# A change to a kernel

A Trainium2 kernel in raw Bass. Each change is traced through the code before it is run; then its result is given, and at the end why.

## The inputs

From the reference program:

~~~python
D_MODEL = 1024
BATCH = 1
SEQ = 1024
DEPTH = 1
DEC_BATCH = 8
DEC_SEQ = 1
PAST_LEN = 8192
PAGE_SIZE = 128
H_RET = 8
DK_RET = 64
DV_RET = 64
RET_WIDTH = H_RET * DV_RET
RET_CHUNK = 128
RET_ROPE_BASE = 10000.0
H_ATT = 8
HD_ATT = 64
ATT_WIDTH = H_ATT * HD_ATT
ATT_ROPE_THETA = 500000.0
ROT_DIMS = HD_ATT // 4
DILATIONS = ((128, 1), (512, 4), (2048, 16))
WINDOW_MAX = 2048
Q_BLOCK = 128
MIX_WIDTH = RET_WIDTH + ATT_WIDTH
PROJ_WIDTH = 4 * RET_WIDTH + 3 * ATT_WIDTH
PROJ_SPLITS = (RET_WIDTH, 2 * RET_WIDTH, 3 * RET_WIDTH, 4 * RET_WIDTH,
               4 * RET_WIDTH + ATT_WIDTH, 4 * RET_WIDTH + 2 * ATT_WIDTH)
D_FF = 2816
CONV_W = 3
PLE_DIM = 256
LN_EPS = 1e-5
ALPHA = (2 * DEPTH) ** 0.25
BETA = (8 * DEPTH) ** -0.25
kernel_name = "hymba_retnet_dilated_convffn_step"
_drawn_inputs = setup_inputs
def setup_inputs(seed: int = 0) -> dict:
    key = jax.random.key(seed)
    ks = jax.random.split(key, 22)
    f32 = jnp.float32
    win_buf = min(WINDOW_MAX, PAST_LEN)
    two_f = 2 * D_FF
    def nrm(k, shape, scale):
        return jax.random.normal(k, shape, f32) * scale
    return {
        'x_prompt': nrm(ks[0], (BATCH, SEQ, D_MODEL), 1.0),
        'x_sample': nrm(ks[1], (DEC_BATCH, DEC_SEQ, D_MODEL), 1.0),
        'cache_k_win': nrm(ks[2], (DEPTH, DEC_BATCH, win_buf, H_ATT, HD_ATT), 1.0),
        'cache_v_win': nrm(ks[3], (DEPTH, DEC_BATCH, win_buf, H_ATT, HD_ATT), 1.0),
        'state_ret': nrm(ks[4], (DEPTH, DEC_BATCH, H_RET, DK_RET, DV_RET), 0.5),
        'state_conv': nrm(ks[5], (DEPTH, DEC_BATCH, CONV_W - 1, two_f), 1.0),
        'p_prompt': nrm(ks[6], (DEPTH, BATCH, SEQ, PLE_DIM), 1.0),
        'p_sample': nrm(ks[7], (DEPTH, DEC_BATCH, DEC_SEQ, PLE_DIM), 1.0),
        'ln_in_g': 1.0 + nrm(ks[8], (D_MODEL,), 0.02),
        'ln_in_b': nrm(ks[9], (D_MODEL,), 0.02),
        'w_in': nrm(ks[10], (DEPTH, D_MODEL, PROJ_WIDTH), D_MODEL ** -0.5),
        'w_out': nrm(ks[11], (DEPTH, MIX_WIDTH, D_MODEL), BETA * MIX_WIDTH ** -0.5),
        'ln1_g': 1.0 + nrm(ks[12], (DEPTH, D_MODEL), 0.02),
        'ln1_b': nrm(ks[13], (DEPTH, D_MODEL), 0.02),
        'w_up': nrm(ks[14], (DEPTH, D_MODEL, two_f), D_MODEL ** -0.5),
        'conv_w': nrm(ks[15], (DEPTH, CONV_W, two_f), CONV_W ** -0.5),
        'conv_b': nrm(ks[16], (DEPTH, two_f), 0.02),
        'w_down': nrm(ks[17], (DEPTH, D_FF, D_MODEL), BETA * D_FF ** -0.5),
        'w_ple_gate': nrm(ks[18], (DEPTH, D_MODEL, D_MODEL), D_MODEL ** -0.5),
        'w_ple_proj': nrm(ks[19], (DEPTH, PLE_DIM, D_MODEL), BETA * PLE_DIM ** -0.5),
        'ln2_g': 1.0 + nrm(ks[20], (DEPTH, D_MODEL), 0.02),
        'ln2_b': nrm(ks[21], (DEPTH, D_MODEL), 0.02),
    }
def setup_inputs(seed=0):
    import zlib
    import numpy as np
    out = dict(_drawn_inputs(seed))
    spreads = {}
    factors = {'ln1_g': 2.824, 'ln1_b': 2.692, 'conv_b': 6.469, 'ln2_g': 2.943, 'ln2_b': 2.748}
    for name, (base, spread) in spreads.items():
        noise = np.random.default_rng([zlib.crc32(name.encode()), seed]).standard_normal(out[name].shape)
        drawn = base * np.exp(spread * noise) if base else spread * noise
        out[name] = __import__('jax').numpy.asarray(drawn.astype(out[name].dtype))
    for name, factor in factors.items():
        out[name] = (out[name] * factor).astype(out[name].dtype)
    return out
~~~

## The kernel

This version passes the check below. Parts that the changes do not touch are left out, as marked.

~~~python
from contextlib import ExitStack
import numpy as np
import concourse.bass as bass
from concourse import mybir
F32 = mybir.dt.float32
F16 = mybir.dt.float16
ALU = mybir.AluOpType
ACT = mybir.ActivationFunctionType
AX_X = mybir.AxisListType.X
ds = bass.ds
P = 128
D = 1024
SEQ = 1024
NB = 8
NT = SEQ // P
KD = D // P
H = 8
E = 64
HP = H // 2
HW = H * E
# ... lines 21 to 32 left out
BASE = 4
PASSES = ((0, 0), (0, 1), (1, 0))
def build(nc, x_prompt, x_sample, cache_k, cache_v, state_ret, state_conv, p_prompt, p_sample,
          ln_in_g, ln_in_b, w_in, w_out, ln1_g, ln1_b, w_up, conv_w, conv_b, w_down,
          w_ple_gate, w_ple_proj, ln2_g, ln2_b,
          c_ident, c_rope_ret, c_rope_att, c_decay, c_gq, c_kdec, c_gchunk, c_mask, c_gsample, c_own, c_sum,
          y_prompt, y_sample, kwin_p, vwin_p, ret_p, conv_p, kwin_s, vwin_s, ret_s, conv_s, debug=None):
    outer = ExitStack()
    with outer:
# ... lines 42 to 44 left out
        own, before = [], []
# ... lines 46 to 81 left out
        scratch = nc.dram_tensor("scratch", (7, NB, HW), F32, kind="Internal").ap()
# ... lines 83 to 85 left out
        w_in_v = w_in.rearrange("a (k p) (j h n) -> p (a k) j h n", p=P, j=7, n=P)
        proj = outer.enter_context(ExitStack())
        STG = sb(proj, "STG", [P, 2, 2, 512])
# ... lines 89 to 92 left out
        GQ = sb(tables, "R_GQ", [P, HP, P])
        KDEC = sb(tables, "R_KDEC", [P, HW])
        GCH = sb(tables, "R_GCH", [P, HP])
        with ExitStack() as st:
# ... lines 97 to 103 left out
            (const_in, stats_done, aggr_done, var_ready, rstd_ready, xn_ready, gained,
             h_ready, h_copied, turned, hi_ready, lo_ready, w_free, whi, tab_in) = sems(
                "const_in stats_done aggr_done var_ready rstd_ready xn_ready gained "
                    "h_ready h_copied turned hi_ready lo_ready w_free whi tab_in")
# ... lines 108 to 112 left out
            w_in_s = sems("w_in_s0 w_in_s1")
            with nc.Block() as block:
                @block.sync
                def _(sp):
                    sp.sem_inc(w_free, 2)
# ... lines 118 to 121 left out
                    def load_w(c):
                        sp.wait_ge(w_free, BASE + c + 1)
                        for k in range(2):
                            sp.dma_start(STG[:, c % 2, k].rearrange("p (j n) -> p j n", j=4),
                                         w_in_v[:, 2 * c + k, 0:4, 0, :]).then_inc(w_in_s[c % 2], 16)
# ... lines 127 to 131 left out
                    load_w(0)
                    load_w(1)
# ... lines 134 to 138 left out
                    load_w(2)
                    load_w(3)
# ... lines 141 to 149 left out
                def _(dve):
# ... lines 151 to 172 left out
                    def split(c):
                        dve.wait_ge(whi, BASE + c + 1)
                        nc.vector.scalar_tensor_tensor(WS[:, 0, 1, 2 * c:2 * c + 2], STG[:, c % 2], S_W,
                                                       WS[:, 0, 0, 2 * c:2 * c + 2], ALU.mult, ALU.subtract).then_inc(w_free, 1)
# ... lines 177 to 248 left out
                def _(act):
# ... lines 250 to 256 left out
                    def split(c):
                        act.wait_ge(w_in_s[c % 2], BASE + 32 * (c // 2) + 32)
                        nc.scalar.activation(WS[:, 0, 0, 2 * c:2 * c + 2], STG[:, c % 2], ACT.Copy,
# ... lines 260 to 277 left out
        with ExitStack() as st:
            STATE = sb(st, "STATE", [P, HP, P])
# ... lines 280 to 298 left out
            (z_ready, z_turned, v_ready, halves, rotated, qkt_ready, qg_ready, kg_ready, scored, sd_ready,
             out_ready, stats, stats_seen, aggr, var_ready, rstd_ready, state_ready, normed, r_ready, r_turned, rhi,
             rlo, pe_go, zs_out, w_free, whi, state_zero) = sems(
                "z_ready z_turned v_ready halves rotated qkt_ready qg_ready kg_ready scored sd_ready "
                    "out_ready stats stats_seen aggr var_ready rstd_ready state_ready normed r_ready r_turned rhi "
                    "rlo pe_go zs_out w_free whi state_zero")
            w_in_s = sems("w_in_s0 w_in_s1")
            def steps(body):
                def run(eng):
                    with eng.Fori(0, HP - 1) as p:
                        body(eng, p, False)
                    body(eng, HP - 1, True)
                return run
            def staggered(body):
                def run(eng):
                    body(eng, 0, "first")
                    with eng.Fori(1, HP - 1) as p:
                        body(eng, p, "middle")
                    body(eng, HP - 1, "last")
                    body(eng, HP, "after")
# ... lines 319 to 327 left out
            with nc.Block() as block:
                @block.sync
                def _(sp):
                    sp.sem_inc(w_free, 2)
                    def body(sp, p, last):
                        for c in range(4):
                            sp.wait_ge(w_free, BASE + 4 * p + c + 1)
                            for k in range(2):
                                if last:
                                    sp.dma_start(STG[:, c % 2, k, 0:384].rearrange("p (j n) -> p j n", j=3),
                                                 w_in_v[:, 2 * c + k, 4:7, 0, :]).then_inc(w_in_s[c % 2], 16)
                                else:
                                    sp.dma_start(STG[:, c % 2, k].rearrange("p (j n) -> p j n", j=4),
                                                 w_in_v[:, 2 * c + k, 0:4, p + 1, :]).then_inc(w_in_s[c % 2], 16)
                        sp.wait_ge(rotated, BASE + 18 * p + 18)
                        sp.wait_ge(v_ready, BASE + 9 * p + 9)
                        sp.dma_start(scratch[0:4, :, ds(p * P, P)].rearrange("j b n -> b j n"),
                                     ZS[:NB].rearrange("b (j n) -> b j n", j=4)).then_inc(zs_out, 16)
                    steps(body)(sp)
                    sp.wait_ge(state_ready, BASE + HP * NT)
# ... lines 348 to 350 left out
                    sp.wait_ge(zs_out, BASE + 16 * HP + 32)
                    clear_before(sp)
                @block.tensor
                def _(pe):
                    def body(pe, p, kind):
                        slot = p % 2
                        for s in range(nsteps(kind)):
                            if kind != "after":
                                n = P if s < NT else NB
                                if s == 0:
                                    pe.wait_ge(w_free, BASE + 4 * p + 2)
# ... lines 362 to 374 left out
                            if t is not None:
                                pe.wait_ge(rotated, BASE + 18 * q + 2 * t + 2)
# ... lines 377 to 381 left out
                            if t is not None:
                                pe.wait_ge(qkt_ready, BASE + 8 * q + t + 1)
                                pe.wait_ge(sd_ready, BASE + 8 * q + t)
                                for h in range(2):
                                    r = slice(h * E, (h + 1) * E)
# ... lines 387 to 410 left out
                def _(act):
                    def body(act, p, kind):
                        cols = 384 if kind == "last" else 512
                        for s in range(nsteps(kind)):
# ... lines 415 to 437 left out
                            if s in (1, 3, 5, 7) and kind != "after":
                                c = s // 2
                                act.wait_ge(w_in_s[c % 2], BASE + 64 * p + 32 * (c // 2) + 32)
                                if c == 0:
                                    act.wait_ge(z_ready, BASE + 9 * p)
                                nc.scalar.activation(WS[:, (p + 1) % 2, 0, 2 * c:2 * c + 2, 0:cols], STG[:, c % 2, :, 0:cols],
# ... lines 444 to 446 left out
                def _(dve):
                    nc.vector.memset(STATE[:], 0.0).then_inc(state_zero, 1)
                    dve.wait_ge(state_zero, BASE + 1)
                    def turn_pairs(p, s, n, out):
                        dve.wait_ge(z_ready, BASE + 9 * p + s + 1)
                        dve.wait_ge(rotated, BASE + 18 * p + 2 * s)
# ... lines 453 to 459 left out
                        nc.vector.tensor_tensor(o[:, :, 0], c[:, :, 0], d[:, :, 1], ALU.subtract).then_inc(rotated, 1)
                        nc.vector.tensor_tensor(o[:, :, 1], c[:, :, 1], d[:, :, 0], ALU.add).then_inc(rotated, 1)
                    def body(dve, p, kind):
                        cols = 384 if kind == "last" else 512
                        for s in range(nsteps(kind)):
# ... lines 465 to 473 left out
                            if t is not None:
                                dve.wait_ge(out_ready, BASE + 8 * q + t - 3)
                                dve.wait_ge(qkt_ready, BASE + 8 * q + t + 1)
                                dve.wait_ge(rotated, BASE + 18 * q + 2 * t + 2)
# ... lines 478 to 487 left out
                            if t is not None:
                                dve.wait_ge(out_ready, BASE + 8 * q + t + 1)
                                for h in range(2):
                                    r = slice(h * E, (h + 1) * E)
# ... lines 492 to 507 left out
                                                               MT[:, 0, qu, u * P:(u + 1) * P], ALU.mult, ALU.subtract).then_inc(rlo, 1)
                            if s in (1, 3, 5, 7) and kind != "after":
                                c = s // 2
                                dve.wait_ge(whi, BASE + 4 * p + c + 1)
                                nc.vector.scalar_tensor_tensor(WS[:, (p + 1) % 2, 1, 2 * c:2 * c + 2, 0:cols], STG[:, c % 2, :, 0:cols],
                                                               S_W, WS[:, (p + 1) % 2, 0, 2 * c:2 * c + 2, 0:cols],
                                                               ALU.mult, ALU.subtract).then_inc(w_free, 1)
                            if t is not None:
                                dve.wait_ge(rstd_ready, BASE + 8 * q + t + 1)
                                for h in range(2):
                                    nc.vector.tensor_scalar(RN[:, h * E:(h + 1) * E], OB[:, h * E:(h + 1) * E], MV[:, h, 0:1],
                                                            RSTD[:, h:h + 1], ALU.subtract, ALU.mult).then_inc(normed, 1)
                                dve.wait_ge(normed, BASE + 16 * q + 2 * t + 2)
                                dve.wait_ge(r_turned, BASE + 8 * q + t - 1)
                                nc.vector.tensor_tensor(R[:, t % 2], RN[:], G[:, t], ALU.mult).then_inc(r_ready, 1)
                    staggered(body)(dve)
                @block.gpsimd
                def _(pool):
                    count_from_base(pool)
                    with pool.Fori(0, HP * NT) as n:
                        pool.wait_ge(var_ready, BASE + n + 1)
                        nc.gpsimd.tensor_tensor(RSTD[:], VE[:], EPSC[:], ALU.pow).then_inc(rstd_ready, 1)
        tables.close()
        end_stage()
        stage[0] = "attention"
        with ExitStack() as st:
            NG = HP * (NT + 1)
            NA = HP * NT
            LS, LP = 2, 5
            S_P = 1024.0
            ROPE = sb(st, "ROPE", [P, NT + 1, 2, E // 8])
            MASK = sb(st, "MASK", [P, SEQ])
            T1 = sb(st, "T1", [P, 64])
            T2 = sb(st, "T2", [P, 64])
            QKV = sb(st, "QKV", [P, 4, 384])
            QK16 = sb(st, "QK16", [P, 2, 2, 256], F16)
            QKT = sb(st, "QKT", [P, 2, NT, 4, P], F16)
            V16 = (WS[:, 0, :, :, 384:512], sb(st, "V16", [P, 2, NT, P], F16))
            PR = sb(st, "PR", [P, 3, SEQ])
            P16 = sb(st, "P16", [P, 4, 2 * SEQ], F16)
            PRT = sb(st, "PRT", [P, 4, 2 * NT, P], F16)
            MX = sb(st, "MX", [P, 4])
            NMX = sb(st, "NMX", [P, 4])
            SUM = sb(st, "SUM", [P, 4])
            RCP = sb(st, "RCP", [P, 4])
            Z, OB = PS[:, 0:2], PS[:, 6:8]
            def S(h):
                return PS[:, 2 + 2 * h:4 + 2 * h].rearrange("p b n -> p (b n)")
            def tile_of(g):
                p, q = divmod(g, NT + 1)
                return (NT * p + q, p, q) if 0 <= g < NG and q < NT else (None, None, None)
            def reach(g, lag):
                i, p, q = tile_of(g - LS - 1)
                if i is not None:
                    return 2 * i + 2 - lag
                return 2 * sum(tile_of(j)[0] is not None for j in range(g - LS))
            def stored(g):
                return sum(48 if i % (NT + 1) == NT else 32 for i in range(g % 4, g, 4))
            (tab_in, z_ready, copied, halves, rotated, qk_hi, qk_lo, v_hi, v_lo, scored, masked, neg_ready, exp_ready, rcp_ready,
             p_hi, p_lo, o_ready, mhi, mlo, w_free, whi, scaled) = sems(
                "tab_in z_ready copied halves rotated qk_hi qk_lo v_hi v_lo scored masked neg_ready exp_ready rcp_ready "
                    "p_hi p_lo o_ready mhi mlo w_free whi scaled")
            w_in_s = sems("w_in_s0 w_in_s1")
            out_st = sems("out_st0 out_st1 out_st2 out_st3")
            qk_turned = sems("qk_turned0 qk_turned1")
            p_turned = sems("p_turned0 p_turned1 p_turned2 p_turned3")
            def split_of(g):
                p, s = divmod(g, NT + 1)
                if g >= NG:
                    return [(4 * (HP - 1) + k, HP - 1, k) for k in (4 + 2 * (g - NG), 5 + 2 * (g - NG)) if k < KD]
                if p == HP - 1:
                    return [(4 * p + s - 4, p, s - 4)] if 4 <= s < NT else []
                return [(4 * p + s // 2, p, s // 2)] if s in (1, 3, 5, 7) else []
            def weights(p, c):
                if p == HP - 1:
                    return WS[:, c // 4, :, 2 * (c % 4):2 * (c % 4) + 2], STG[:, c % 2]
                return WS[:, (p + 1) % 2, :, 2 * c:2 * c + 2, 0:384], STG[:, c % 2, :, 0:384]
            with nc.Block() as block:
                @block.sync
                def _(sp):
# ... lines 588 to 601 stand in the diff
                            sp.wait_ge(qk_lo, BASE + i + 1)
                            sp.wait_ge(qk_turned[i % 2], BASE + 16 * (i // 2))
# ... lines 604 to 625 stand in the diff
                            sp.wait_ge(p_lo, BASE + x + 1)
                            if i >= 2:
                                sp.wait_ge(o_ready, BASE + i - 1)
# ... lines 629 to 643 stand in the diff
                    clear_before(sp)
                @block.gpsimd
                def _(pool):
                    count_from_base(pool)
                    for g in range(NG):
                        i, p, q = tile_of(g)
                        if i is None:
                            continue
                        pool.wait_ge(rotated, BASE + 2 * g + 2)
                        if i >= 2:
                            pool.wait_ge(qk_turned[i % 2], BASE + 16 * (i // 2))
                        nc.gpsimd.tensor_scalar(QK16[:, i % 2, 0], QKV[:, g % 4, 0:256], 1.0, None, ALU.mult).then_inc(qk_hi, 1)
                        pool.wait_ge(qk_hi, BASE + i + 1)
                        nc.gpsimd.tensor_tensor(QK16[:, i % 2, 1], QKV[:, g % 4, 0:256], QK16[:, i % 2, 0], ALU.subtract).then_inc(qk_lo, 1)
                        if p >= 2:
                            pool.wait_ge(o_ready, BASE + NT * (p - 1))
                        nc.gpsimd.tensor_scalar(V16[p % 2][:, 0, q], QKV[:, g % 4, 256:384], 1.0, None, ALU.mult).then_inc(v_hi, 1)
                        pool.wait_ge(v_hi, BASE + i + 1)
                        nc.gpsimd.tensor_tensor(V16[p % 2][:, 1, q], QKV[:, g % 4, 256:384], V16[p % 2][:, 0, q], ALU.subtract).then_inc(v_lo, 1)
                @block.tensor
                def _(pe):
                    def project(g):
                        p, s = divmod(g, NT + 1)
                        n = P if s < NT else NB
                        if s == 0:
                            pe.wait_ge(w_free, BASE + 4 * p + 2)
                        if g >= 2:
                            pe.wait_ge(copied, BASE + g - 1)
                        for k in range(KD):
                            for a, b in PASSES:
                                mm = nc.tensor.matmul(Z[:n, g % 2, 0:384], HT[:, a, k, s * P:s * P + n],
                                                      WS[:, p % 2, b, k, 0:384], start=(k == 0 and (a, b) == (0, 0)),
                                                      stop=(k == KD - 1 and (a, b) == (1, 0)))
                        mm.then_inc(z_ready, 1)
                    def score(g):
                        i, p, q = tile_of(g)
                        if i is None:
                            return
                        pe.wait_ge(qk_turned[i % 2], BASE + 16 * (i // 2 + 1))
                        if i >= 1:
                            pe.wait_ge(qk_turned[(i - 1) % 2], BASE + 16 * ((i - 1) // 2 + 1))
                        pe.wait_ge(masked, BASE + 2 * i)
                        for c in range(q // 4 + 1):
                            n = min(4, q + 1 - 4 * c)
                            for a, b in PASSES:
                                for h in range(2):
                                    r = slice(h * E, (h + 1) * E)
                                    mm = nc.tensor.matmul(PS[:, 2 + 2 * h + c, 0:n * P], QKT[r, p % 2, q, 2 * a],
                                                          QKT[r, p % 2, 4 * c:4 * c + n, 2 * b + 1],
                                                          start=(a, b) == (0, 0), stop=(a, b) == (1, 0))
                        mm.then_inc(scored, 1)
                    def values(g):
                        i, p, q = tile_of(g)
                        if i is None:
                            return
                        for h in range(2):
                            x = 2 * i + h
                            pe.wait_ge(p_turned[x % 4], BASE + 16 * (x // 4 + 1))
                        pe.wait_ge(v_lo, BASE + i + 1)
                        if q % 4 == 0 and i >= 8:
                            pe.wait_ge(mlo, BASE + i // 4 - 1)
                        for kb in range(q + 1):
                            for a, b in PASSES:
                                for h in range(2):
                                    mm = nc.tensor.matmul(OB[h * E:(h + 1) * E, q // 4, (q % 4) * P:(q % 4 + 1) * P],
                                                          V16[p % 2][:, b, kb, h * E:(h + 1) * E],
                                                          PRT[:, (2 * i + h) % 4, a * (q + 1) + kb],
                                                          start=(kb == 0 and (a, b) == (0, 0)), stop=(kb == q and (a, b) == (1, 0)))
                        mm.then_inc(o_ready, 1)
                    for g in range(NG + LP):
                        if g < NG:
                            project(g)
                        score(g - LS)
# ... lines 717 to 722 stand in the diff
                        nc.scalar.activation(PR[:, x % 3, 0:w], PR[:, x % 3, 0:w], ACT.Exp, scale=ATT_SCALE,
                                             bias=NMX[:, x % 4:x % 4 + 1], accum_out=SUM[:, x % 4:x % 4 + 1]).then_inc(exp_ready, 1)
                    def high(x):
                        w = (x // 2 % NT + 1) * P
                        act.wait_ge(rcp_ready, BASE + x + 1)
                        if x >= 4:
                            act.wait_ge(p_turned[x % 4], BASE + 16 * (x // 4))
                        nc.scalar.activation(P16[:, x % 4, 0:w], PR[:, x % 3, 0:w], ACT.Identity,
                                             scale=RCP[:, x % 4:x % 4 + 1]).then_inc(p_hi, 1)
                    def soften(g):
                        i, p, q = tile_of(g - LS - 1)
                        if i is None:
                            for x in range(max(0, reach(g - 1, 1)), reach(g, 1)):
                                high(x)
                            return
                        for x in (2 * i, 2 * i + 1):
                            exponential(x)
                            if x > reach(g - 1, 1):
                                high(x - 1)
                    def split(g):
                        for n, p, c in split_of(g):
                            if p < HP - 1:
                                act.wait_ge(w_in_s[c % 2], BASE + 64 * p + 32 * (c // 2) + 32)
                            else:
                                act.wait_ge(w_in_s[c % 2], BASE + 64 * p + 16 * (c // 2) + 16)
                            act.wait_ge(z_ready, BASE + (NT + 1) * (p if c < 4 else HP))
                            if p == HP - 1:
                                act.wait_ge(o_ready, BASE + NT * p)
                            dst, src = weights(p, c)
                            nc.scalar.activation(dst[:, 0], src, ACT.Copy, scale=S_W).then_inc(whi, 1)
                    def copy(g):
                        if g >= NG:
                            return
                        s = g % (NT + 1)
                        n = P if s < NT else NB
                        act.wait_ge(z_ready, BASE + g + 1)
                        if g >= 4:
                            act.wait_ge(out_st[g % 4], BASE + stored(g))
                            act.wait_ge(v_lo, BASE + g - 3 - (g - 4) // (NT + 1) - (1 if (g - 4) % (NT + 1) == NT else 0))
                        nc.scalar.activation(QKV[:n, g % 4], Z[:n, g % 2, 0:384], ACT.Copy, scale=UNSCALE).then_inc(copied, 1)
                    def out(g):
                        i, p, q = tile_of(g)
                        if i is not None and q % 4 == 3:
                            act.wait_ge(o_ready, BASE + i + 1)
                            nc.scalar.activation(MT[:, 0, HP + p, (q - 3) * P:(q + 1) * P], OB[:, q // 4], ACT.Copy,
                                                 scale=S_ACT / S_P).then_inc(mhi, 1)
                    for g in range(NG + LP + 2):
# ... lines 770 to 775 stand in the diff
                    dve.wait_ge(tab_in, BASE + 32)
                    def mask(x):
                        w = (x // 2 % NT + 1) * P
                        dve.wait_ge(scored, BASE + x // 2 + 1)
                        dve.wait_ge(p_lo, BASE + x - 2)
                        nc.vector.tensor_tensor_reduce(
                            out=PR[:, x % 3, 0:w], in0=S(x % 2)[:, 0:w], in1=MASK[:, SEQ - w:SEQ], scale=1.0, scalar=3 * NEG,
                            op0=ALU.add, op1=ALU.max, accum_out=MX[:, x % 4:x % 4 + 1]).then_inc(masked, 1)
                        dve.wait_ge(masked, BASE + x + 1)
                        nc.vector.tensor_scalar(NMX[:, x % 4:x % 4 + 1], MX[:, x % 4:x % 4 + 1], -ATT_SCALE, None,
                                                ALU.mult).then_inc(neg_ready, 1)
                    def invert(x):
                        b = x % 4
                        dve.wait_ge(exp_ready, BASE + x + 1)
                        nc.vector.tensor_scalar(SUM[:, b:b + 1], SUM[:, b:b + 1], 1.0 / S_P, None, ALU.mult).then_inc(scaled, 1)
                        dve.wait_ge(scaled, BASE + x + 1)
                        nc.vector.reciprocal(RCP[:, b:b + 1], SUM[:, b:b + 1]).then_inc(rcp_ready, 1)
                    def low(x):
                        w = (x // 2 % NT + 1) * P
                        dve.wait_ge(rcp_ready, BASE + x + 1)
                        dve.wait_ge(p_hi, BASE + x + 1)
                        nc.vector.scalar_tensor_tensor(P16[:, x % 4, w:2 * w], PR[:, x % 3, 0:w], RCP[:, x % 4:x % 4 + 1],
                                                       P16[:, x % 4, 0:w], ALU.mult, ALU.subtract).then_inc(p_lo, 1)
                    def soften(g):
                        i, p, q = tile_of(g - LS - 1)
                        if i is None:
                            for x in range(max(0, reach(g - 1, 1)), reach(g, 1)):
                                invert(x)
                            for x in range(max(0, reach(g - 1, 2)), reach(g, 2)):
                                low(x)
                            return
                        for x in (2 * i, 2 * i + 1):
                            mask(x)
                            if x > max(0, reach(g - 1, 1)):
                                invert(x - 1)
                            if x > 1 + max(0, reach(g - 1, 2)):
                                low(x - 2)
                    def split(g):
                        for n, p, c in split_of(g):
                            dve.wait_ge(whi, BASE + n + 1)
                            dst, src = weights(p, c)
                            nc.vector.scalar_tensor_tensor(dst[:, 1], src, S_W, dst[:, 0], ALU.mult, ALU.subtract).then_inc(w_free, 1)
                    def rotate(g):
                        if g >= NG:
                            return
                        s = g % (NT + 1)
                        n = P if s < NT else NB
                        dve.wait_ge(copied, BASE + g + 1)
                        dve.wait_ge(rotated, BASE + 2 * g)
                        o = QKV[:n, g % 4, 0:256].rearrange("p (g e) -> p g e", g=4)
                        z = o[:, :, 0:16].rearrange("p g (a e) -> p g a e", a=2)
                        c, d = (x[:n].rearrange("p (g a e) -> p g a e", a=2, e=8) for x in (T1, T2))
                        for j, dst in ((0, c), (1, d)):
                            nc.vector.tensor_tensor(dst, z, ROPE[:n, s, j].unsqueeze(1).unsqueeze(1).broadcast_to([n, 4, 2, 8]),
                                                    ALU.mult).then_inc(halves, 1)
                        dve.wait_ge(halves, BASE + 2 * g + 2)
                        nc.vector.tensor_tensor(o[:, :, 0:8], c[:, :, 0], d[:, :, 1], ALU.subtract).then_inc(rotated, 1)
                        nc.vector.tensor_tensor(o[:, :, 8:16], c[:, :, 1], d[:, :, 0], ALU.add).then_inc(rotated, 1)
                    def out(g):
                        i, p, q = tile_of(g)
                        if i is not None and q % 4 == 3:
                            dve.wait_ge(mhi, BASE + i // 4 + 1)
                            w = MT[:, :, HP + p, (q - 3) * P:(q + 1) * P]
                            nc.vector.scalar_tensor_tensor(w[:, 1], OB[:, q // 4], S_ACT / S_P, w[:, 0], ALU.mult,
                                                           ALU.subtract).then_inc(mlo, 1)
                    for g in range(NG + LP + 2):
                        soften(g)
                        split(g)
                        out(g - LP - 1)
                        rotate(g)
        proj.close()
        end_stage()
        stage[0] = "samples"
        R8 = NB * H
        PAT = 3
        LOG3 = float(np.log(3.0)) / ATT_SCALE
        with ExitStack() as st:
            ROW = sb(st, "ROW", [P, 7, E])
            GAM = sb(st, "GAM", [P, 1])
            OWN = sb(st, "OWN", [P, H])
# ... lines 856 to 884 left out
            def mix_parts(odd, j):
                r = slice(odd * E, (odd + 1) * E)
                src = MPS[r, j * R8:(j + 1) * R8].rearrange("p (b k t) -> p t k b", b=NB, t=2)[:, odd]
                return src, MTS[r, :, j * HP:(j + 1) * HP]
# ... lines 889 to 896 left out
            with nc.Block() as block:
                @block.sync
                def _(sp):
                    def load_k(b):
# ... lines 901 to 903 left out
                        sp.dma_start(QB[:, b], scratch[4, b:b + 1].broadcast_to([P, HW])).then_inc(k_in[b % 2], 16)
# ... lines 905 to 916 left out
                    for half in range(2):
                        r = slice(half * R8, (half + 1) * R8)
                        d = slice(half * E // 2, (half + 1) * E // 2)
                        sp.dma_start(GAM[r], c_gsample, allow_slow_non_contiguous=True).then_inc(ss_in, 16)
                        sp.dma_start(ROW[r], scratch.rearrange("j b (h e) -> (b h) j e", e=E)).then_inc(row_in, 16)
                        sp.dma_start(QKH[r], scratch[0:2].rearrange("j b (h e) -> (b h) j e", e=E)[:, :, d]).then_inc(ss_in, 16)
# ... lines 923 to 1056 left out
        with ExitStack() as st:
            WG = sb(st, "WG", [P, 2, KD + PLE // P, D], F16)
            STG = sb(st, "STG", [P, 2, D])
# ... lines 1060 to 1074 left out
            w_in_s = sems("w_in_s0 w_in_s1")
# ... lines 1076 to 1079 left out
            UP = STG[:].rearrange("p a (k n) -> p (a k) n", n=2 * P)
            with nc.Block() as block:
                @block.sync
                def _(sp):
                    for j, v in ((0, ln1_g), (1, ln1_b)):
                        sp.dma_start(LNP[:, j], v.broadcast_to([P, D])).then_inc(ln_in, 16)
                    for c, src in enumerate(chunks):
                        if c >= 2:
                            sp.wait_ge(wlo, BASE + c - 1)
                        sp.dma_start(STG[:, c % 2], src).then_inc(w_in_s[c % 2], 16)
# ... lines 1090 to 1162 left out
                def _(act):
                    def split(c, u, i):
                        act.wait_ge(w_in_s[u], BASE + 16 * i + 16)
                        nc.scalar.activation(WG[:, 0, c], STG[:, u], ACT.Copy, scale=S_W).then_inc(whi, 1)
# ... lines 1167 to 1215 left out
                def _(dve):
                    def split(c):
                        dve.wait_ge(whi, BASE + c + 1)
                        nc.vector.scalar_tensor_tensor(WG[:, 1, c], STG[:, c % 2], S_W, WG[:, 0, c], ALU.mult,
# ... lines 1220 to 1587 left out
def constants():
# ... lines 1589 to 1601 left out
    head = 2 * np.arange(HP)[None, :] + (np.arange(P) // E)[:, None]
# ... lines 1603 to 1613 left out
_INS = ['x_prompt', 'x_sample', 'cache_k_win', 'cache_v_win', 'state_ret', 'state_conv', 'p_prompt', 'p_sample',
        'ln_in_g', 'ln_in_b', 'w_in', 'w_out', 'ln1_g', 'ln1_b', 'w_up', 'conv_w', 'conv_b', 'w_down',
# ... lines 1616 to 1635 left out
~~~

## The check

Each version is built for the chip and then run in the instruction-level simulator with its race detector on. The run must end, and the outputs must be finite and agree with the reference within bounds. A version can fail by a data race, a semaphore race, a deadlock, NaN or inf, wrong values, a read of memory that it has not written, or a refusal by the build. The simulator fills memory that was never written with NaN and refuses most reads of bytes that still belong to an earlier tile. The race detector takes semaphore waits and drains, with what follows from them, as order. Queue order serves between TensorE's matmuls and transposes, except in the row-tile case below; on another engine it does not order a compute instruction's write after an earlier compute instruction's read, whatever the distance. It also counts as data races, when nothing orders them, two engines on one PSUM bank and 32-partition quadrant, reads included; two matmuls from different row tiles of one tiling mode into one bank and quadrant; and two Pool instructions in which different Q7 cores both read or both write the same 16 partitions, the cores being counted from each operand's start partition. A wait on an engine's compute instruction covers its earlier compute instructions. Most reads of SBUF or PSUM bytes last written under another tensor's name are refused, padding included.

## Change 1, to the kernel above

~~~diff
--- before.py
+++ after.py
@@ -588,14 +588,6 @@
                     sp.sem_inc(w_free, 2)
                     for dst, src in ((ROPE, c_rope_att), (MASK, c_mask)):
                         sp.dma_start(dst[:], src).then_inc(tab_in, 16)
-                    def load_w(p, c):
-                        sp.wait_ge(w_free, BASE + 4 * p + c + 1)
-                        if p == HP - 1:
-                            sp.dma_start(STG[:, c % 2], w_out[0, c * P:(c + 1) * P].rearrange("p (c n) -> p c n", c=2)).then_inc(w_in_s[c % 2], 16)
-                            return
-                        for k in range(2):
-                            sp.dma_start(STG[:, c % 2, k, 0:384].rearrange("p (j n) -> p j n", j=3),
-                                         w_in_v[:, 2 * c + k, 4:7, p + 1, :]).then_inc(w_in_s[c % 2], 16)
                     def turn_qk(g):
                         i, p, q = tile_of(g)
                         if i is not None:
@@ -604,22 +596,6 @@
                             if p >= 2:
                                 sp.wait_ge(scored, BASE + NT * (p - 1))
                             sp.dma_start_transpose(QKT[:, p % 2, q], QK16[:, i % 2].rearrange("p a n -> p (a n)")).then_inc(qk_turned[i % 2], 16)
-                    def store(g):
-                        if not 0 <= g < NG:
-                            return
-                        p, s = divmod(g, NT + 1)
-                        sp.wait_ge(rotated, BASE + 2 * g + 2)
-                        for j, pr, sm in ((1, kwin_p, kwin_s), (2, vwin_p, vwin_s)):
-                            cols = slice(j * P, (j + 1) * P)
-                            if s < NT:
-                                sp.dma_start(pr.rearrange("a b (t p) h e -> p (a b t) (h e)", p=P)[:, s, p * P:(p + 1) * P],
-                                             QKV[:, g % 4, cols]).then_inc(out_st[g % 4], 16)
-                            else:
-                                sp.dma_start(sm.rearrange("a b t h e -> (a b t) (h e)")[:, p * P:(p + 1) * P],
-                                             QKV[:NB, g % 4, cols]).then_inc(out_st[g % 4], 16)
-                        if s == NT:
-                            sp.dma_start(scratch[4:7, :, p * P:(p + 1) * P].rearrange("j b n -> b j n"),
-                                         QKV[:NB, g % 4].rearrange("b (j n) -> b j n", j=3)).then_inc(out_st[g % 4], 16)
                     def turn_p(g):
                         for x in range(max(0, reach(g - 1, 2)), reach(g, 2)):
                             i, q = x // 2, x // 2 % NT
@@ -629,15 +605,7 @@
                             sp.dma_start_transpose(PRT[:, x % 4, 0:2 * (q + 1)],
                                                    P16[:, x % 4, 0:2 * (q + 1) * P]).then_inc(p_turned[x % 4], 16)
                     for g in range(NG + LP + 2):
-                        p, s = divmod(g, NT + 1)
                         turn_qk(g - 1)
-                        store(g - 1)
-                        if g < NG:
-                            for c in ({0: (0, 1), 5: (2,), 6: (3,), 7: (4,), 8: (5,)} if p == HP - 1 else {0: (0, 1), 2: (2,), 4: (3,)}).get(s, ()):
-                                load_w(p, c)
-                        if g == NG + 1:
-                            load_w(HP - 1, 6)
-                            load_w(HP - 1, 7)
                         turn_p(g)
                     for u in range(4):
                         sp.wait_ge(out_st[u], BASE + stored(NG + u))
@@ -717,6 +685,38 @@
                         values(g - LP)
                 @block.scalar
                 def _(act):
+                    def load_w(p, c):
+                        act.wait_ge(w_free, BASE + 4 * p + c + 1)
+                        if p == HP - 1:
+                            act.dma_start(STG[:, c % 2], w_out[0, c * P:(c + 1) * P].rearrange("p (c n) -> p c n", c=2)).then_inc(w_in_s[c % 2], 16)
+                            return
+                        for k in range(2):
+                            act.dma_start(STG[:, c % 2, k, 0:384].rearrange("p (j n) -> p j n", j=3),
+                                         w_in_v[:, 2 * c + k, 4:7, p + 1, :]).then_inc(w_in_s[c % 2], 16)
+                    def store(g):
+                        if not 0 <= g < NG:
+                            return
+                        p, s = divmod(g, NT + 1)
+                        act.wait_ge(rotated, BASE + 2 * g + 2)
+                        for j, pr, sm in ((1, kwin_p, kwin_s), (2, vwin_p, vwin_s)):
+                            cols = slice(j * P, (j + 1) * P)
+                            if s < NT:
+                                act.dma_start(pr.rearrange("a b (t p) h e -> p (a b t) (h e)", p=P)[:, s, p * P:(p + 1) * P],
+                                             QKV[:, g % 4, cols]).then_inc(out_st[g % 4], 16)
+                            else:
+                                act.dma_start(sm.rearrange("a b t h e -> (a b t) (h e)")[:, p * P:(p + 1) * P],
+                                             QKV[:NB, g % 4, cols]).then_inc(out_st[g % 4], 16)
+                        if s == NT:
+                            act.dma_start(scratch[4:7, :, p * P:(p + 1) * P].rearrange("j b n -> b j n"),
+                                         QKV[:NB, g % 4].rearrange("b (j n) -> b j n", j=3)).then_inc(out_st[g % 4], 16)
+                    def loads(g):
+                        p, s = divmod(g, NT + 1)
+                        if g < NG:
+                            for c in ({0: (0, 1), 5: (2,), 6: (3,), 7: (4,), 8: (5,)} if p == HP - 1 else {0: (0, 1), 2: (2,), 4: (3,)}).get(s, ()):
+                                load_w(p, c)
+                        if g == NG + 1:
+                            load_w(HP - 1, 6)
+                            load_w(HP - 1, 7)
                     def exponential(x):
                         w = (x // 2 % NT + 1) * P
                         act.wait_ge(neg_ready, BASE + x + 1)
@@ -770,6 +770,8 @@
                         soften(g)
                         split(g)
                         out(g - LP - 1)
+                        store(g - 1)
+                        loads(g)
                         copy(g)
                 @block.vector
                 def _(dve):
~~~

### Trace

1. Hunks in the diff's order.
 - Sync, first hunk: `load_w` leaves. It touches `STG`, `w_free`, `w_in_s0/1`, `w_in_v` and `w_out`.
 - Sync, second hunk: `store` leaves. It touches `QKV`, `rotated`, `out_st0..3`, the window outputs and `scratch[4:7]`.
 - Sync, third hunk: the loop over g keeps `turn_qk(g - 1)` and `turn_p(g)`. The calls of `store` and `load_w` go. The final `out_st` waits stay.
 - Scalar, fourth hunk: `load_w` and `store` arrive with `act` as issuer, and `loads(g)` wraps the old schedule with the same chunk tables.
 - Scalar, fifth hunk: the loop body becomes `soften`, `split`, `out`, `store(g - 1)`, `loads(g)`, `copy(g)`.

2. Legality of the moved DMAs. They are plain copies between DRAM and SBUF, with no cast. The Trainium skill says DMAs issued from ACT are HWDGE like those from SP. The DMA transposes all remain on sync, so there is still one transposing stream. Nothing here is refused by engine or memory.

3. Are the `store` DMAs still ordered against the writers of `QKV`? `act.wait_ge(rotated, BASE + 2 * g + 2)` moves along with the function. At g=0 it needs BASE+2, which is both rotation writes of tile 0. Those follow `dve.wait_ge(copied, BASE + g + 1)`, so columns 256:384 written by the copy are covered too. Slot reuse is guarded in `copy`: at g=4, `act.wait_ge(out_st[g % 4], BASE + stored(g))` needs BASE+32, the two stores of g=0. At g=12 the predecessors in slot 0 are g=0, 4 and 8, and g=8 is a sample step with three DMAs, giving 32+32+48=112. The increments are unchanged, so the buffer closes.

4. Can `store(g - 1)` on the scalar queue block the DVE work it waits for? At g=1 it waits for `rotated` ≥ BASE+2, produced by DVE's `rotate(0)`. That needs `copied` ≥ BASE+1 from `copy(0)`, issued in the scalar iteration 0. In general DVE iteration g-1 needs scalar results from iterations up to g-1, and the scalar engine is then in iteration g. The order of the queue satisfies it.

5. Is `STG` still protected? `act.wait_ge(w_free, BASE + 4 * p + c + 1)` with n=4p+c and the initial `sp.sem_inc(w_free, 2)` requires n-1 DVE splits, so chunk n-2 in the same slot has been read by DVE. DVE's split follows `whi`, which is the scalar read. For n=0 and n=1 the needs are BASE+1 and BASE+2, met by the sync increment. No STG race follows from the change of issuer.

6. The new placement puts the producer of `w_in_s` on the same queue as its consumer. Does each `load_w` come before the `split` that waits for it? In the scalar loop, `split(g)` stands before `loads(g)`, so a chunk must be loaded in an earlier iteration than its split. NT=8, HP=4, NG=36.
 - For p=0: loads at s=0 (c=0,1), s=2 (c=2), s=4 (c=3). Splits at s=1, 3, 5, 7 for c=0, 1, 2, 3. At g=1 the wait is `w_in_s[0]` ≥ BASE+32, supplied by two DMAs of 16 at g=0. Every load is earlier by at least one iteration.
 - For p=2, a middle pass: c=2 split at s=5 needs `w_in_s[0]` ≥ BASE+128+32+32=BASE+192. Passes 0 and 1 give 128, c=0 gives 32, and c=2, loaded at s=2, gives 32. It is met.

7. The load's own wait in those passes: at g=2, c=2 needs `w_free` ≥ BASE+3, one DVE split. That split is in DVE iteration 1, whose `whi` came from scalar iteration 1. At s=4, c=3 needs BASE+4, two splits, the second at s=3. Both come before without needing a later scalar instruction.

8. The last pass, p=3, with w_out. `split_of` gives c=0..3 at s=4..7 (g=31..34). Loads: c=0,1 at g=27, c=2 at g=32, c=3 at g=33, c=4 at g=34, c=5 at g=35. Split c=2 at g=33 comes after its load at g=32, and c=3 at g=34 after g=33. Load c=2 at g=32 needs `w_free` ≥ BASE+15, 13 splits, which is through c=0 at g=31. At g=36, `split_of(36)` gives k=4 and 5, loaded at 34 and 35. These close.

9. Then g=37, which is NG+1 and within `range(NG + LP + 2)`=range(43). `split_of(37)` evaluates `k in (4 + 2 * (g - NG), 5 + 2 * (g - NG))`=(6, 7), both under KD=8. So the scalar queue meets, inside `split(37)`, `act.wait_ge(w_in_s[c % 2], BASE + 64 * p + 16 * (c // 2) + 16)`. For c=6 that is slot 0 and BASE+192+48+16=BASE+256.
 What has been added to `w_in_s[0]` by then? Passes 0 to 2 add 64 each, 192. The last pass adds 16 each for c=0, 2 and 4, 48. The sum is BASE+240.
 The missing 16 comes from `load_w(HP - 1, 6)`, and its only call is now under `if g == NG + 1:` in `loads(37)`, behind `split(37)` on the same scalar queue. The scalar queue waits in order, so the DMA is never issued.

10. Could another engine supply that increment? Sync lost its `load_w` altogether, and no other printed line of this stage increments `w_in_s`. The baseline value BASE is already in both sides of the count. In the version before, sync reached g==37 on its own queue, where its two loads waited for `w_free` from the splits of chunks 4 and 5 at g=36, so the same textual iteration number was harmless. Here the wait has no way out.

11. Remaining places. `store(35)` at g=36 precedes the block, so all stores are issued, and the sync tail's `out_st` waits can pass. DVE stops at its `split(37)` on `whi` for chunk 30, and `mlo` etc. after it stay undone. Nothing in the moved accesses showed an unordered pair, and `w_free` waits keep one count that every contributor must reach.

12. Weighing: the access checks of steps 3 and 5 close, and the wait of step 9 cannot be met on any schedule, since its producer sits later in the same queue. The run is expected to stop in the attention stage with the scalar engine waiting on `w_in_s0` at BASE+240 of BASE+256. The forecast is a deadlock.

Verdict before the run: it deadlocks (chance of passing: 2 in 100).

### Result

The version deadlocked.

~~~text
DeadlockException: Deadlock detected!
simulate(): machine quiescent with 9 timeline(s) still parked — deadlock:
  Core 0: ACT waits for an instruction of its own.
  The program has branches, so an instruction said to be still to come may never run.
  Core 0: ACT is stuck at I-7464 (EventSemaphore, just before kernel.py:752): attention_w_in_s0 (Sem174) is 244 and must be >= 260. ACT I-7471 (DMACopy, kernel.py:691) would add 16, but comes 4 instructions after this wait, on the same engine.
  Core 0: PL is stuck at I-8572 (EventSemaphore, just after kernel.py:630): barrier_Pool_Activation_PE_DVE_SP_gather (Sem96) is 0 and must be >= 4. SP I-8569 (Drain, just before kernel.py:905) would add 1, but comes 36 instructions after I-4180, where SP is stuck; 15 more instructions would add to it.
  Core 0: PE is stuck at I-6728 (EventSemaphore, just before kernel.py:676): attention_p_turned2 (Sem184) is 244 and must be >= 260. SP I-4181 (DmaTransposeAnt, kernel.py:605) would add 16, but comes 1 instruction after I-4180, where SP is stuck.
  Core 0: SP is stuck at I-4180 (EventSemaphore, just before kernel.py:605): attention_p_lo (Sem167) is 66 and must be >= 67. DVE I-8552 (TensorScalarPtr, kernel.py:799) would add 1, but comes 5 instructions after I-8543, where DVE is stuck; 1 more instruction
~~~

## Trying a fix

Step 9 found it. ACT's line shows `attention_w_in_s0` at 244, needing 260: with `BASE = 4`, these are the step's BASE+240 and BASE+256. I-7471, four instructions later on ACT, is `load_w(HP - 1, 6)`. Both final loads must be issued before `split(37)`.

~~~diff
--- before.py
+++ after.py
@@ -715,5 +715,5 @@
                             for c in ({0: (0, 1), 5: (2,), 6: (3,), 7: (4,), 8: (5,)} if p == HP - 1 else {0: (0, 1), 2: (2,), 4: (3,)}).get(s, ()):
                                 load_w(p, c)
-                        if g == NG + 1:
+                        if g == NG:
                             load_w(HP - 1, 6)
                             load_w(HP - 1, 7)
~~~

At g=36 the loads follow `split(36)`, whose `whi` increments let DVE finish chunks 4 and 5. That gives `w_free` BASE+19 and BASE+20, so both slots are free before refill. The new risk is the scalar queue waiting for DVE's `soften(36)` and `split(36)`, but all scalar results they need are already issued. The remaining doubt is a race among the moved DMAs that the deadlock hid; their printed waits close. Chance of passing: 90 in 100.

The patched version passed the check.

The pass confirms that issuing both final loads at `if g == NG:` ends the deadlock, and that the moved DMAs race nowhere in the simulator; it was not run on a chip. The patch cures the fault and keeps the change. In iteration 36 the scalar queue now waits for DVE's splits of chunks 4 and 5, but this adds no dependence for `soften(37)`: it begins with `exponential(62)`, whose `neg_ready` comes from `mask(62)`, and DVE issues that after both splits.

## Why change 1 failed

The rule, from code and message, is that a queue cannot pass a wait that needs an increment which only a later instruction of the same queue gives. A chip would hang too (not run): the Trainium skill names unsatisfiable semaphore waits as a cause of hangs.

The trace in hindsight. The forecast of a deadlock was right, by the real cause, and step 9 decided it.

Step 11 has one error. "`whi` for chunk 30" is wrong: `split_of(37)` begins with n = 4·3+6 = 18, so DVE's wait there is `whi` ≥ BASE+19. Its "the sync tail's `out_st` waits can pass" holds for their counts, as all stores are issued, but sync does not reach them: SP is parked before a `turn_p` transpose, with `p_lo` at 66 and 67 needed (x=62). That DVE stands in `split(37)` is likely; the message does not quote its wait.

The patched version's pass bears out steps 3 and 5 in the simulator. The starting value BASE of the semaphores rests on left-out lines (the body of `count_from_base`); the printed 244 = 4+240 agrees with it.

To carry over. When DMA loads move from their own queue onto the queue that waits for them, check for every chunk, above all in the tail iterations after the main count, that the load is issued before its wait in that queue's order.
